# A change to a kernel

A Trainium2 kernel in raw Bass. Each change is traced through the code before it is run; then its result is given, and at the end why.

## The inputs

From the reference program:

~~~python
D_MODEL = 1024
BATCH = 1
SEQ = 1024
DEPTH = 2
NORM_EPS = 1e-6
D_FF = 4 * D_MODEL
QBLK = 128
NEG_INF = -1e30
FORCE_SCORE = 1e4
NUM_BUCKETS = 32
MAX_DISTANCE = 1024
LRU_WIDTH = D_MODEL // 2
LRU_BLOCKS = 8
LRU_BLOCK_DIM = LRU_WIDTH // LRU_BLOCKS
CONV_WIDTH = 4
LRU_C = 8.0
MLA_HEADS = 8
MLA_NOPE = 64
MLA_ROPE = 32
MLA_QK = MLA_NOPE + MLA_ROPE
MLA_V = 64
MLA_Q_RANK = 384
MLA_KV_RANK = 256
ROPE_THETA = 10000.0
HY_SPLITS = (LRU_WIDTH, LRU_WIDTH, MLA_Q_RANK, MLA_KV_RANK, MLA_ROPE)
HY_IN = sum(HY_SPLITS)
HY_OUT = LRU_WIDTH + MLA_HEADS * MLA_V
NSA_HEADS = 16
NSA_GROUPS = 2
NSA_HPG = NSA_HEADS // NSA_GROUPS
NSA_DK = 64
NSA_DV = 64
NSA_KV = NSA_GROUPS * NSA_DK
CMP_BLOCK = 32
CMP_STRIDE = 16
CMP_HIDDEN = 256
SLC_BLOCK = 64
SLC_TOPN = 8
WINDOW = 512
NSA_SPLITS = (NSA_HEADS * NSA_DK,) + (NSA_KV,) * 6 + (3 * NSA_HEADS,)
NSA_IN = sum(NSA_SPLITS)
NSA_OUT = NSA_HEADS * NSA_DV
N_EVEN = (DEPTH + 1) // 2
N_ODD = DEPTH // 2
~~~

The reference program's inputs, by name, type and shape:

~~~text
x: float32 [1, 1024, 1024]
rel_bias: float32 [32, 16]
norm_mix: float32 [2, 1024]
norm_mlp: float32 [2, 1024]
mlp_w1: float32 [2, 1024, 4096]
mlp_w2: float32 [2, 4096, 1024]
hy_w_in: float32 [1, 1024, 1696]
lru_conv_w: float32 [1, 4, 512]
lru_conv_b: float32 [1, 512]
lru_wa: float32 [1, 8, 64, 64]
lru_ba: float32 [1, 8, 64]
lru_wx: float32 [1, 8, 64, 64]
lru_bx: float32 [1, 8, 64]
lru_lambda: float32 [1, 512]
mla_q_norm: float32 [1, 384]
mla_kv_norm: float32 [1, 256]
mla_w_uq: float32 [1, 384, 768]
mla_w_ukv: float32 [1, 256, 1024]
mla_qn_q: float32 [1, 96]
mla_qn_k: float32 [1, 96]
hy_w_out: float32 [1, 1024, 1024]
nsa_w_in: float32 [1, 1024, 1840]
nsa_cmp_pos_k: float32 [1, 32, 64]
nsa_cmp_w1_k: float32 [1, 2048, 256]
nsa_cmp_w2_k: float32 [1, 256, 64]
nsa_cmp_pos_v: float32 [1, 32, 64]
nsa_cmp_w1_v: float32 [1, 2048, 256]
nsa_cmp_w2_v: float32 [1, 256, 64]
nsa_q_norm: float32 [1, 64]
nsa_k_norm: float32 [1, 3, 64]
nsa_w_out: float32 [1, 1024, 1024]
~~~

## The kernel

This version passes the check below. Parts that the changes do not touch are left out, as marked.

~~~python
from contextlib import ExitStack
import concourse.bass as bass
from concourse import mybir
F32 = mybir.dt.float32
F32R = mybir.dt.float32r
ALU = mybir.AluOpType
ACT = mybir.ActivationFunctionType
AX = mybir.AxisListType.X
P = 128
S = 1024
D = 1024
NT = S // P
KC = D // P
HALF = 512
# ... lines 15 to 50 left out
N_UP = 14
N_DOWN = 14
N_W = N_UP + N_DOWN
# ... lines 54 to 64 left out
def build_program(nc, xT, pieces, cst, sel, prm, gatew, relx, onehot, w1c, w2c, blkind, out):
    ctx = ExitStack()
    with ctx:
        base = (nc.sbuf_base + 63) // 64 * 64
        A0, A_W = 0, 14848
        B0 = A0 + A_W
        W0 = B0 + 16384
        G0 = W0 + 16384
        C0 = G0 + 4096
        def at(name, word, shape, dt=F32):
            return nc.alloc_sbuf_tensor_at(name, shape, dt, offset=base + 4 * word)
# ... lines 76 to 79 left out
        ps = ctx.enter_context(nc.psum_tensor("ps", [P, 8, HALF], F32))
# ... lines 81 to 111 left out
        hid_hi = [at("hid_hi0", A0 + 8192, [P, 4, HALF], F32R), at("hid_hi1", G0, [P, 4, HALF], F32R)]
        hid_lo = [at("hid_lo0", A0 + 10240, [P, 4, HALF], F32R), at("hid_lo1", G0 + 2048, [P, 4, HALF], F32R)]
        xsq = at("xsq", G0, [P, 2, S])
        xacc = at("xacc", G0 + 2048, [P, S])
        xrs = at("xrs", A0 + 10240, [P, S])
        xdiag = at("xdiag", A0 + 8192, [P, NT, P])
        NA, ND, NU, NQ = ([at("%s%d" % (n, k), o, [P] + shape) for k, o in enumerate((o1, o2))]
                          for n, o1, o2, shape in (("nah", G0, A0 + 13312, [HALF]), ("ndh", G0 + 512, A0 + 13824, [4, P]),
                                                   ("nuh", G0 + 1024, A0 + 8192, [2, HALF]),
                                                   ("nqh", G0 + 2048, A0 + 12288, [2, HALF])))
        U_hi = at("U_hi", B0, [P, KC, S], F32R)
        U_lo = at("U_lo", B0 + 8192, [P, KC, S], F32R)
        W_hi = at("W_hi", W0, [P, 4, PIECE], F32R)
        W_lo = at("W_lo", W0 + 8192, [P, 4, PIECE], F32R)
        W_hi0 = at("W_hi0", B0 + 14336, [P, PIECE], F32R)
        U_lo2 = at("U_lo2", A0 + 8192, [P, 2, S], F32R)
        W_raw = at("W_raw", W0 + 8192, [P, 4, PIECE])
        RING = [A0 + 8192 + 1024 * i for i in range(4)] + [G0 + 1024 * i for i in range(3)]
        RH = [at("RH%d" % i, o, [P, HALF], F32R) for i, o in enumerate(RING)]
        RL = [at("RL%d" % i, o + HALF, [P, HALF], F32R) for i, o in enumerate(RING)]
        RT = [at("RT%d" % i, o + HALF, [P, HALF]) for i, o in enumerate(RING)]
        RAW = [at("RAW%d" % k, o, [P, 4, HALF]) for k, o in enumerate((A0 + 12288, W0 + 6144))]
# ... lines 134 to 144 stand in the diff
        RHC = at("RHC", W0 + 13824, [P, HALF])
        U_raw = at("U_raw", B0 + 8192, [P, KC, S])
        U_rawh = at("U_rawh", B0, [P, KC, S])
        oh = at("oh", A0 + 11264, [33, ES_N + EW_N + 1120])
        esb = at("esb", A0 + 5120, [NH, ES_N + EW_N + 1120])
        rel = at("rel", A0 + 14336, [33, NH])
        lr = at("lr", A0, [P, LC, S])
        xg = at("xg", A0 + 4096, [P, LC, S])
        krope = at("krope", A0 + 8192, [32, S])
        kvlat = at("kvlat", A0 + 9216, [P, KVC, S])
        qlat = at("qlat", A0 + 11264, [P, QRC, S])
        gw = at("gw", A0 + 9216, [P, 2, LC, P])
        LX, LA, LI = ([at("%s%d" % (n, k), o + 1024 * j, [P, S]) for k, o in enumerate((G0, A0 + 4096))]
                      for j, n in enumerate(("xc", "lra", "lri")))
        lsq = at("lsq", G0 + 3072, [P, 2, HALF])
        lacc = at("lacc", A0 + 7168, [P, S])
        kr = at("kr", A0 + 14336, [P, NT, ROPE])
        krt = at("krt", A0 + 14592, [P, NT, ROPE])
        Q = at("Q", A0 + 4096, [P, NT, MH, MQK])
        K = at("K", B0, [P, NT, MH, MQK])
        V = at("V", B0 + 6144, [P, NT, MH * MV])
        kvl_hi = at("kvl_hi", G0, [P, KVC, S], F32R)
        kvl_lo = at("kvl_lo", G0 + 2048, [P, KVC, S], F32R)
# ... lines 168 to 173 left out
        MX = [at("MX%d" % k, o, [P, S]) for k, o in enumerate([G0 + 1024 * k for k in range(4)] + [W0 + 1024 * k for k in range(3)])]
        MT = [at("MT%d" % k, o, [P, S]) for k, o in enumerate((W0 + 3072, W0 + 9216, W0 + 10240, W0 + 11264))]
# ... lines 176 to 180 left out
        T4 = at("T4", G0, [P, 4, S])
        SQR = at("SQR", A0 + 14336, [P, 2, 2 * P])
        SQQ = at("SQQ", G0, [P, 2, HALF])
        W1C = [at("W1C%d" % k, W0 + 4096 + 8192 * (k % 2) + 2048 * (k // 2), [P, 8, CMP_HID]) for k in range(4)]
        TP = at("TP", A0 + 12288, [P, NG, 16, NCMP])
        HCT = at("HCT", G0 + 2048, [P, 4, 2, NCMP])
        W2C = at("W2C", G0 + 2560, [P, 2, 2, DK])
        CTMP = at("CTMP", G0 + 2816, [NCMP, NG, DK])
        GT = at("GT", G0 + 3072, [GATES, S])
# ... lines 190 to 194 left out
        MT16 = [at("MT16_%d" % k, o, [NSEL, S]) for k, o in enumerate((A0 + 13056, W0 + 12288))]
# ... lines 196 to 206 left out
        PT = [at("PT%d" % k, o, [P, S]) for k, o in enumerate((G0 + 3072, A0 + 12288, A0 + 13312, B0 + 14848))]
        PX = [at("PX%d" % k, o, [P, S]) for k, o in enumerate([W0 + 1024 * k for k in range(4)] + [G0 + 1024 * k for k in range(3)])]
        PTC = [at("PTC%d" % k, o, [NCMP, S]) for k, o in enumerate((W0 + 12288, G0 + 2048))]
# ... lines 210 to 214 left out
        STQ = at("STQ", G0, [P, 2, NT, 2, DK])
        PC = [at("PC%d" % k, o, [P, NT, NCMP]) for k, o in enumerate([W0 + 12288 + 2432 + 504 * k for k in range(3)]
                                                                     + [B0 + 14848, B0 + 14848 + 504])]
        PACC = at("PACC", G0 + 3072, [P, NG, NT, NCMP])
# ... lines 219 to 223 left out
        hm_d = dram("hm_d", [P, KC, S])
        hid_d = dram("hid_d", [N_UP, P, 7, HALF])
# ... lines 226 to 235 left out
        X_PARTS = ((0, 1), (1, 2), (2, 4), (4, 6), (6, 8))
        x_in = [sem("x_in%d" % k) for k in range(len(X_PARTS))]
# ... lines 238 to 241 left out
        waited = sem("register_waited")
# ... lines 243 to 247 left out
        sp_dve, sp_act = sem("softplus_dve"), sem("softplus_act")
# ... lines 249 to 252 left out
        m_rope, m_krope, m_up, m_upev = sem("krope_T"), sem("krope_in_K"), sem("up_ready"), sem("up_evac")
# ... lines 254 to 260 left out
        up_ready, up_free, sq_ok, hh, hl, dn_ready, dn_free = (
            sem("mlp_" + x) for x in "up_ready up_free sq hid_hi hid_lo down_ready down_free".split())
        class Again:
            def __init__(self, sem, base):
                self.sem, self.base = sem, base
            def at(self, n):
                return self.sem, self.base + n
        s_raw = Again(l_cv, 12)
        s_shi = Again(l_conv, 4)
        s_slo = Again(l_gate, 8)
        u_add = Again(l_sig, 8)
        u_hi = Again(l_tanh, 4)
        u_lod = Again(l_exp, 4)
        u_lop = Again(l_ix, 4)
        f_up = Again(l_aa, 4)
        f_copy = Again(l_t2, 4)
        f_hid = Again(l_mult, 4)
        f_relu = Again(l_b, 8)
        sq21 = Again(l_scan, 4)
        f_dn = Again(l_done, 4)
        f_ev = Again(m_g, 5)
        f_res = Again(m_hi, 5)
        q_hi = Again(m_lo, 5)
# ... lines 284 to 289 stand in the diff
        f_out = [Again(cst_in, 16), Again(ones_ok, 1)]
        q_in = [Again(b_ready, 7), Again(b_evac, 7)]
        out_done = sem("out_done")
        w_in, t4_in, ki_in = sem("cmp_w_in"), sem("cmp_T4_in"), sem("block_rows_in")
        c_tp, c_mm, c_gelu, c_out, c_sm, c_sd, c_gate = (
            sem("cmp_" + x) for x in "TP mm gelu out small sd gate".split())
        gd_in = sem("gains_in")
        k_sc, k_tr, k_hi, k_lo, k_cp, k_zero = (sem("nsa_k_" + x) for x in "scaled tr hi lo copied zero".split())
        q_zero = sem("q_rows_zero")
        cb_in = sem("cb_in")
        t_st, t_tr, t_hi, t_lo = (sem("q_" + x) for x in "staged T hi lo".split())
        t_sv = [sem("q_saved0"), sem("q_saved1")]
        e_qk, e_add, e_max, e_sub, e_exp, e_norm, e_acc, e_gated, e_tp, e_tpev, e_pv, e_o = (
            sem("c_" + x) for x in "qk add max sub exp norm acc gated tp tpev pv o".split())
        i_tp, i_tpev, i_mm, i_dve, i_mtr, i_mtrev, i_sv = (
            sem("imp_" + x) for x in "tp tpev mm dve mtr mtrev saved".split())
        a_in = [sem("head_q_in0"), sem("head_q_in1")]
        r_in = [sem("head_bias_in0"), sem("head_bias_in1")]
        x_qk, x_max, x_exp, x_ri, x_nm, x_t, x_cpa, x_cpv, x_pv, x_ev = (
            sem("attn_" + x) for x in "qk max exp rinv gated T copy_act copy_dve pv out".split())
        block = ctx.enter_context(nc.Block())
        MLP_UNITS = 2
        T0, T1 = slice(0, HALF), slice(HALF, S)
        U_SIDE = (((U_hi[:, 0:4, T0]), (U_lo[:, 0:4, T0])), (SH[0], SL[0]), (SH[1], SL[1]),
                  (U_hi[:, 4:8, T0], U_lo[:, 4:8, T0]), (SH[2], SL[2]), (U_hi[:, 0:4, T1], U_lo[:, 0:4, T1]),
                  (U_hi[:, 4:8, T1], U_lo[:, 4:8, T1]))
        def sub_tile(b, i):
            if b == 2:
                c, t = ((0, T1), (1, T1), (2, T1), (3, T1), (6, T0), (7, T0), (4, T1))[i]
                return U_hi[:, c, t], U_lo[:, c, t]
            if i in (0, 1, 6):
                c = (2 * i if i < 2 else 4) + b
                return U_hi[:, c, T0], U_lo[:, c, T0]
            k, c = (i - 2) // 2, (i - 2) % 2 * 2 + b
# ... lines 324 to 337 stand in the diff
            if q == 2:
                return f_up.at(7 * (14 * L + 14))
# ... lines 340 to 346 stand in the diff
        def unit_ready(L, n, i):
# ... lines 348 to 354 stand in the diff
            return RAW[n % 2][:, q, :].rearrange("p (k c) -> p k c", k=2)
        def ring(t, n):
            return t[:].rearrange("p (k c) -> p k c", k=4 if n < N_UP else 2)
        def units_in(L, n):
            return 16 * (14 * L + n // 2 + 1) + 16 * sum(m >= N_UP and m % 2 == n % 2 for m in range(n + 1)) + 16 * 7 * L
        def dram_piece(p):
            return p if p < P_IN1 else p - 4 + MLP_PIECES
        U_BANKS = ((4, 5, 6), (0, 1, 2))
        PROD_BANK = (0, 2, 0, 1, 0, 2, 0)
        D_BANKS = ((2, 3), (0, 1))
        def down_bank(d, i):
            return (D_BANKS[d % 2], (4, 5), (6, 7))[PROD_BANK[i]]
        EV = ((1, 2), (3, 4), (5, 6), (7, 7), (8, 9), (10, 10), (11, 11))
        def index(k, half):
            return 2 * k - 1 + half
        def out_bank(n):
            return n % 8 if n % 8 < 4 else 4 + n % 2
        def bank_user(n):
            return max(m for m in range(-1, n) if m < 0 or out_bank(m) == out_bank(n))
        Z1_BANKS = (0, 1, 2, 4, 5, 6, 7)
        def word(i):
# ... lines 376 to 399 left out
        M_NO = {x: n for n, x in enumerate(M_SEQ)}
# ... lines 401 to 445 left out
        def mlp_pe(pe, first_units, mm3, piece_read, pieces_read_now, sum_squares, spread, p0, layer):
            n0 = MLP_UNITS * layer
# ... lines 448 to 451 left out
            def up(n, s):
                for m in range(4):
                    if s == 0 and m % 2 == 0:
                        pe.wait_ge(ready, n * 2 + (p0 + 1 + m // 2))
                    pe.wait_ge(up_free, (n + n0) * 4 + m + 1)
# ... lines 457 to 460 left out
                    last.then_inc(up_ready, 1)
                    if s == 1 and m % 2 == 1:
                        piece_read()
            def down(n, s):
                pe.wait_ge(hl, (n + n0) * 4 + 6)
                for dc in range(KC):
# ... lines 467 to 477 left out
                    if n == MLP_UNITS - 1 and layer == 0 and dc == 0:
                        sum_squares(2, 0)
                    if n == MLP_UNITS - 1 and layer == 0 and dc == 2:
                        spread(2, 0)
            def fast_up(u):
                gu = N_UP * layer + u
                for i in range(7):
# ... lines 485 to 488 left out
                    if u == 1 and i == 0:
                        pe.wait_ge(up_free, 8 * layer + 12)
                    if i == 0 and u >= 2:
                        pe.wait_ge(*f_relu.at(gu - 1))
                    elif i == 1 and u >= 2:
                        pe.wait_ge(*f_hid.at(10 * (gu - 2) + 5))
                    elif i == 2:
                        pe.wait_ge(*f_copy.at(3 * gu + 1))
                    elif i == 3 and u >= 2:
                        pe.wait_ge(*f_hid.at(10 * (gu - 2) + 1))
                    elif i == 4:
                        pe.wait_ge(*f_copy.at(3 * gu + 3))
                    elif i == 6:
# ... lines 502 to 506 left out
                    last.then_inc(f_up.sem, 1)
            def fast_down(d):
                gd, n = N_DOWN * layer + d, N_UP + d
                for i in range(7):
                    pe.wait_ge(*unit_ready(layer, n, i))
                    if d % 2 == 0:
                        pe.wait_ge(*q_lo.at(sub_no(layer, d + 1, i)))
# ... lines 514 to 519 left out
                    elif i == 1 and d:
                        pe.wait_ge(*f_ev.at(11 * (gd - 1) + 10))
                    elif i == 3 and d:
# ... lines 523 to 527 left out
                            w = slice(k * 256 + m * P, k * 256 + (m + 1) * P)
                            a_hi, a_lo = sub_tile((d // 2 * 2 + k) % 3, i)
                            last = mm3(ps[:, down_bank(d, i)[m], :], RH[i][:, w], RL[i][:, w], a_hi, a_lo,
                                       k == 0 and i in (0, 1, 3), k == 1, i not in (0, 1, 3))
                        last.then_inc(f_dn.sem, 1)
            def up_bank(m):
                def operands(kc):
                    return (ps[:, m, :], *up_weights(m, kc), U_hi[:, kc, 0:HALF], U_lo[:, kc, 0:HALF])
                return operands
            pe.wait_ge(ready, p0 + 2)
            pe.wait_ge(up_free, 4 * n0 + 4)
            first_units([up_bank(m) for m in range(4)], up_ready, n_lo, KC * index(k, 0),
                        {1: lambda: sum_squares(k, 1), 3: lambda: spread(k, 1)})
            pe.wait_ge(n_lo, KC * (index(k, 1) + 1))
            up(1, 1)
            for u in range(N_UP):
                fast_up(u)
            for d in range(N_DOWN):
                fast_down(d)
            pe.wait_ge(*f_ev.at(11 * N_DOWN * (layer + 1)))
            down(0, 0)
            down(1, 1)
# ... lines 550 to 561 stand in the diff
                    act.wait_ge(used, P_MLP0 + 1 + (P_MLP1 - P_MLP0) * L)
                if j == 3:
                    act.wait_ge(up_ready, (1 + MLP_UNITS * L) * 4 + 4)
                src = (H[:, 4:8, T1], H[:, 0:4, T0], H[:, 0:4, T1], H[:, 4:8, T0])[j]
                A(SH[j][:] if j < 3 else U_hi[:, 0:4, T1], src, ACT.Copy).then_inc(s_shi.sem, 1)
            def unit_high(n, i):
                w = N_W * L + n
                if i == 0:
                    act.wait_ge(*u_in[n % 2].at(units_in(L, n)))
                if i in (1, 2, 4, 6):
                    act.wait_ge(*u_add.at(4 * w + (1, 3, 2, 4)[(1, 2, 4, 6).index(i)]))
                act.wait_ge(*ring_free(L, n, i))
                src = ring(RT[i], n) if i in (1, 2) else quarter(n, (B11, None, None, B21, B12, B22, B11)[i])
                A(ring(RH[i], n), src, ACT.Copy).then_inc(u_hi.sem, 1)
            def put_aside(u, j):
                gu = N_UP * L + u
                act.wait_ge(*f_up.at(7 * gu + j + 1))
                if u:
                    act.wait_ge(*f_hid.at(10 * (gu - 1) + (1, 3, 5)[j]))
                A((CX, CW, CY)[j][:], ps[:, U_BANKS[u % 2][(0, 2, 0)[j]], :], ACT.Copy).then_inc(f_copy.sem, 1)
            def hidden_last(u):
                gu = N_UP * L + u
                act.wait_ge(*f_up.at(7 * gu + 7))
                if u:
                    act.wait_ge(*f_hid.at(10 * (gu - 1) + 8))
                A(H21[:], ps[:, U_BANKS[u % 2][0], :], ACT.Relu).then_inc(f_relu.sem, 1)
                act.wait_ge(*f_relu.at(gu + 1))
                A(H21[:], H21[:], ACT.Square).then_inc(sq21.sem, 1)
            def sub_high(q, i):
                if q == 0:
                    act.wait_ge(*f_hid.at(10 * (14 * L + 11) + 10))
                elif q == 1:
                    act.wait_ge(*f_hid.at(10 * (14 * L + 12) + 10))
                else:
# ... lines 596 to 625 stand in the diff
                    unit_high(N_UP + d + 1, i)
                    if d + 2 < N_DOWN:
                        sub_high(d + 2, i)
            for j in range(2):
                act.wait_ge(*p_in.at(64 * (L + 1)))
                A(U_hi[:, 4 * j:4 * j + 4, T1], U_raw[:, 4 * j:4 * j + 4, T1], ACT.Copy).then_inc(split_hi, 1)
            for s in range(2):
                act.wait_ge(*f_dn.at(14 * (14 * L + 13) + (8, 14)[s]))
                for m in range(4):
                    A(hid_hi[s][:, m, :], PHR[s][:, m, :], ACT.Copy).then_inc(hh, 1)
        def mlp_dve(dve, sum_first, norm_steps, layer):
            V_ = nc.vector
            n0 = MLP_UNITS * layer
            L = layer
            def comb_sum(j):
                A11, A12, A21, A22 = H[:, 0:4, T0], H[:, 4:8, T0], H[:, 0:4, T1], H[:, 4:8, T1]
                o, x, y, op = ((A22, A21, A22, ALU.add), (A21, A11, A21, ALU.subtract), (A11, A22, A11, ALU.subtract),
                               (A12, A12, A11, ALU.subtract))[j]
                dve.wait_ge(n_lo, KC * (index(2 * L + 1, 1) + 1))
                if j:
                    dve.wait_ge(*s_raw.at(4 * L + j))
                V_.tensor_tensor(o, x, y, op).then_inc(s_raw.sem, 1)
            def comb_low(j):
                dve.wait_ge(*s_shi.at(4 * L + j + 1))
                src = (H[:, 4:8, T1], H[:, 0:4, T0], H[:, 0:4, T1], H[:, 4:8, T0])[j]
                hi, lo = (SH[j][:], SL[j][:]) if j < 3 else (U_hi[:, 0:4, T1], U_lo[:, 0:4, T1])
                V_.tensor_tensor(lo, src, hi.bitcast(F32), ALU.subtract).then_inc(s_slo.sem, 1)
            def unit_low(n, i):
                w = N_W * L + n
                dve.wait_ge(*u_hi.at(7 * w + i + 1))
                if i == 2:
                    dve.wait_ge(*u_add.at(4 * w + 4))
                src = ring(RT[i], n) if i in (1, 2) else quarter(n, (B11, None, None, B21, B12)[i])
                V_.tensor_tensor(ring(RL[i], n), src, ring(RH[i], n).bitcast(F32),
# ... lines 660 to 678 stand in the diff
                V_.tensor_tensor(t[4], t[0], H21[:], ALU.subtract).then_inc(f_hid.sem, 1)
                dve.wait_ge(*f_hid.at(10 * gu + 7))
                V_.tensor_tensor(t[2], t[1], t[0], ALU.subtract).then_inc(f_hid.sem, 1)
                dve.wait_ge(*f_hid.at(10 * gu + 9))
                V_.tensor_tensor(t[5], t[3], t[2], ALU.subtract).then_inc(f_hid.sem, 1)
            def sub_low(q, i):
                dve.wait_ge(*q_hi.at(sub_no(L, q, i)))
                hi, lo = sub_tile(q % 3, i)
                V_.tensor_tensor(lo, sub_raw(q, i), hi.bitcast(F32), ALU.subtract).then_inc(q_lo.sem, 1)
            def collect(d, i):
                gd = N_DOWN * L + d
                c0, c1 = (4 if i in (1, 2, 4, 5) else 0) + 2 * (d % 2), T1 if i in (1, 4, 6) else T0
                b = down_bank(d, i)
                first = d == 0 and i in (0, 1, 2, 6)
                if i in (0, 1, 2, 4):
                    for m in range(2):
                        o = H[:, c0 + m, c1]
                        dve.wait_ge(*f_dn.at(14 * gd + 2 * i + m + 1))
                        if i == 4:
                            dve.wait_ge(*f_ev.at(11 * gd + EV[1][m]))
                        elif d >= 2:
                            dve.wait_ge(*f_ev.at(11 * (gd - 2) + EV[(3, 4, 5)[i]][m]))
                        if first:
                            V_.tensor_copy(o, ps[:, b[m], :]).then_inc(f_ev.sem, 1)
                        else:
                            V_.tensor_tensor(o, o, ps[:, b[m], :], ALU.add).then_inc(f_ev.sem, 1)
                    return
                o = H[:, c0:c0 + 2, c1]
                dve.wait_ge(*f_dn.at(14 * gd + 2 * i + 2))
                if i < 6:
                    dve.wait_ge(*f_ev.at(11 * gd + (2 if i == 3 else 6)))
                elif d >= 2:
                    dve.wait_ge(*f_ev.at(11 * (gd - 2) + 11))
                if first:
                    V_.tensor_copy(o, ps[:, b[0]:b[0] + 2, :]).then_inc(f_ev.sem, 1)
                else:
# ... lines 715 to 721 stand in the diff
                dve.wait_ge(hh, 8 * L + 4 * s + m + 1)
                V_.tensor_tensor(hid_lo[s][:, m, :], PHR[s][:, m, :], hid_hi[s][:, m, :].bitcast(F32), ALU.subtract
                                 ).then_inc(hl, 1)
            comb_sum(0)
            comb_sum(1)
            comb_sum(2)
# ... lines 728 to 767 stand in the diff
                    if 1 <= i <= 5 and d + 1 < N_DOWN:
                        unit_low(N_UP + d + 1, i - 1)
                    if i and d + 2 < N_DOWN:
                        sub_low(d + 2, i - 1)
                    if i == 3 and d in (1, 3, 5, 7):
                        add_residual(d // 2)
                    if d == N_DOWN - 1 and i in (4, 5):
                        hidden(0, 2 * (i - 4))
                        hidden(0, 2 * (i - 4) + 1)
                if d + 2 < N_DOWN:
                    sub_low(d + 2, 6)
            for m in range(4):
                hidden(1, m)
            def add_one(n, s, dc):
                cols = slice(s * HALF, (s + 1) * HALF)
                dve.wait_ge(dn_ready, (n + n0) * 8 + dc + 2)
                dve.wait_ge(dn_free, (n + n0) * 8 + dc + 4)
                V_.tensor_tensor(H[:, dc, cols], H[:, dc, cols], ps[:, 4 + dc % 4, :], ALU.add
                                 ).then_inc(dn_free, 1)
            def add(n, s, sum_first=None):
                for dc in range(KC):
# ... lines 789 to 792 left out
            add(MLP_UNITS - 2, 0, None if layer else sum_first)
            if layer:
                add(MLP_UNITS - 1, 1)
            else:
                norm_steps(2, G_MIX1, lambda dc: add_one(MLP_UNITS - 1, 1, dc))
        def mlp_pool(pool, split_one, layer):
# ... lines 799 to 815 left out
            def unit_low(n, i):
                w = N_W * L + n
                pool.wait_ge(*u_hi.at(7 * w + i + 1))
                G_.tensor_tensor(ring(RL[i], n), quarter(n, (B22, B11)[i - 5]), ring(RH[i], n).bitcast(F32), ALU.subtract
                                 ).then_inc(u_lop.sem, 1)
            for n in range(N_W):
                unit_sums(n)
                for i in range(5, 7):
                    unit_low(n, i)
# ... lines 825 to 829 left out
        def mlp_sp(sp, load, layer):
            L = layer
            p0 = (P_MLP0, P_MLP1)[L]
            dma = nc.sync.dma_start
            def spill(half, c):
                cols = (T0, T1)[half]
                sp.wait_ge(o_added, 16 * L + 8 * half + c + 1)
                dma(hm_d[:, c, cols], H[:, c, cols]).then_inc(s_spill.sem, 16)
            def load_plain(j):
                sp.wait_ge(used, p0 + j - 3)
                dma(W_raw[:, (p0 + j) % 4, :], pieces[M_PIECE[L] + 2 * j]).then_inc(loaded[(p0 + j) % 4], 16)
            def load_unit(n):
                if n >= 2:
                    sp.wait_ge(*u_lod.at(5 * (N_W * L + n - 1)))
                    sp.wait_ge(*u_lop.at(2 * (N_W * L + n - 1)))
                if n < N_UP:
                    dma(RAW8[n % 2][:], pieces[M_PIECE[L] + 4 + 2 * n].rearrange("p (k c) -> p k c", k=KC)).then_inc(u_in[n % 2].sem, 16)
                    return
                d = n - N_UP
                for k in range(2):
                    src = pieces[M_PIECE[L] + 5 + 2 * SUB_ORDER[d // 2 * 2 + k]].rearrange("p (q j c) -> p q j c", q=4, j=2)
                    dma(RAW[n % 2][:, :, k * 256:(k + 1) * 256], src[:, :, d % 2, :]).then_inc(u_in[n % 2].sem, 16)
            def store_plain(s, m):
                sp.wait_ge(sq_ok, (s + MLP_UNITS * L) * 4 + m + 1)
# ... lines 854 to 867 stand in the diff
                else:
                    dma(RHC[:], src[:, 0, :]).then_inc(q_in[1].sem, 16)
                    dma(U_rawh[:, 5:8, T1], src[:, 1:4, :]).then_inc(q_in[1].sem, 16)
                    dma(U_raw[:, 5:8, T1], src[:, 4:7, :]).then_inc(q_in[1].sem, 16)
# ... lines 872 to 878 stand in the diff
            spill(1, 0)
            spill(1, 1)
            load_plain(0)
            spill(1, 2)
            spill(1, 3)
            load_plain(1)
            for c in range(4, KC):
                spill(1, c)
            sp.wait_ge(x_lo, KC + L * KC)
            load_unit(0)
            for m in range(4):
                store_plain(0, m)
            sp.wait_ge(*p_out.at(128 * L + 64))
            for m in range(4):
                store_plain(1, m)
            sp.wait_ge(used, p0 + 2)
            load_unit(1)
            for u in range(N_UP):
                load_unit(u + 2)
# ... lines 898 to 907 stand in the diff
            load_residual(0)
            load_residual(1)
            for d in range(N_DOWN):
                if d and N_UP + d + 2 < N_W:
                    load_unit(N_UP + d + 2)
                if d == 3:
                    load_residual(2)
                if d == 5:
                    load_residual(3)
                if d + 4 < N_DOWN:
                    load_sub(d + 4)
            sp.wait_ge(*q_lo.at(98 * (L + 1)))
            sp.wait_ge(*f_dn.at(14 * (14 * L + 12)))
            for j in range(2):
                dma(U_raw[:, 4 * j:4 * j + 4, T1], pieces[M_PIECE[L] + 1 + 2 * j].rearrange("p (c n) -> p c n", c=4)).then_inc(p_in.sem, 16)
            sp.wait_ge(*p_out.at(128 * (L + 1)))
            for s in range(2):
                dma(PHR[s][:], hp_d[s]).then_inc(p_in.sem, 16)
        SP_COUNT = 27
        Z0 = 28
        ZE = 28
# ... lines 929 to 940 left out
        def _(sp):
# ... lines 942 to 947 left out
            for p, piece in enumerate((0, 1, 4, 5, 6, 2, 3, 7, 8, 9, 10, 11)):
                if p >= 4:
                    sp.wait_ge(used, p - 3)
                if p == 1:
                    for k in (2, 3, 4):
                        c0, c1 = X_PARTS[k]
                        if k < 4:
                            sp.wait_ge(x_in[k - 2], 16)
                        nc.sync.dma_start(H[:, c0:c1, :], xT[:, c0:c1, :]).then_inc(x_in[k], 16)
# ... lines 957 to 962 left out
                    for k in (2, 4):
                        sp.wait_ge(x_in[k], 16)
# ... lines 965 to 1247 left out
        def _(pe):
# ... lines 1249 to 1339 left out
            def z0_chunk(c):
# ... lines 1341 to 1344 left out
                for half, b, ks in project_cols(0, p, c % 2, lambda h: (2 * c + h) % 4, m_):
                    pe.wait_ge(*z0_freed(2 * c + half - 4))
                    for kc, (wh, wl, uh, ul) in enumerate(ks):
# ... lines 1348 to 1398 left out
            for t in range(NT):
                for j in range(2):
# ... lines 1401 to 1403 left out
                    elif n >= 4:
                        pe.wait_ge(*z0_freed(20 + n))
                    elif n >= 2:
# ... lines 1407 to 1469 left out
            def m_weigh(s):
# ... lines 1471 to 1473 left out
                elif s % NT == 0:
# ... lines 1475 to 1547 left out
            pe.wait_ge(dn_free, 4 + 8 * MLP_UNITS - 3)
            first_units([z1_unit(t, P_IN1, t) for t in range(4)], z_ready, n_lo, KC * index(2, 0),
                        {2: lambda: sum_squares(2, 1), 7: lambda: spread(2, 1)})
            pe.wait_ge(dn_free, 4 + 8 * MLP_UNITS)
            first_units([z1_unit(t, P_IN1, t) for t in range(4, 7)], z_ready, n_lo, KC * index(2, 1))
            n = 7
            for p in (P_IN1, P_IN1 + 2, P_KC1, P_KV1, P_GATE1):
                pair = p not in (P_KC1, P_GATE1)
                pe.wait_ge(ready, p + 1 + pair)
                if p == P_KC1:
                    for c in range(2):
                        for half, b, ks in project_cols(0, p, c, lambda h: Z1_BANKS[(n + h) % 7]):
                            pe.wait_ge(z_evac, n + half - 6 + ZE)
                            for kc, (wh, wl, uh, ul) in enumerate(ks):
# ... lines 1562 to 1564 left out
                elif p == P_GATE1:
                    for half, b, ks in project_cols(0, p, 0, lambda h: Z1_BANKS[(n + h) % 7], GATES):
                        pe.wait_ge(z_evac, n + half - 6 + ZE)
                        for kc, (wh, wl, uh, ul) in enumerate(ks):
# ... lines 1569 to 1758 left out
            def weigh_p(s):
# ... lines 1760 to 1764 left out
                elif s == 0:
# ... lines 1766 to 1788 left out
        def _(act):
            A = nc.scalar.activation
            act.sem_inc(up_free, 4)
            act.dma_start(pr[:], prm[:, :]).then_inc(const_in, 16)
            for k in range(2):
                c0, c1 = X_PARTS[k]
                act.dma_start(H[:, c0:c1, :], xT[:, c0:c1, :]).then_inc(x_in[k], 16)
            def square(k, half, c):
                q = index(k, half)
                if k == 2:
                    act.wait_ge(dn_free, 4 + 8 * (MLP_UNITS - 2 + half) + c + 1)
                    act.wait_ge(hl, 4 * MLP_UNITS + 2)
# ... lines 1801 to 1804 left out
                elif half:
                    act.wait_ge(n_acc, 7 * q)
                A(NQ[k == 2][:, c % 2, :], H[:, c, half * HALF:(half + 1) * HALF], ACT.Square).then_inc(n_sq, 1)
# ... lines 1808 to 1816 left out
            def norm(k):
# ... lines 1818 to 1822 left out
                if k == 2:
                    act.wait_ge(dn_free, 4 + 8 * MLP_UNITS)
# ... lines 1825 to 1827 left out
            A(sm[:, 4:8], sm[:, 0:4], ACT.Exp, scale=-1.0).then_inc(sp_act, 1)
            for c in range(KC):
                for k in range(len(X_PARTS)):
                    if X_PARTS[k][0] == c:
                        act.wait_ge(x_in[k], 16)
# ... lines 1833 to 1835 left out
                A(xsq[:, c % 2, :], H[:, c, :], ACT.Square).then_inc(n_sq, 1)
# ... lines 1837 to 1857 left out
            def z0_out(c):
                for half in range(2):
# ... lines 1860 to 1863 left out
                    if c < 9:
# ... lines 1865 to 1868 left out
                        elif c == 7:
                            act.wait_ge(m_ssq, 1)
                        elif c == 8:
                            act.wait_ge(m_acc, half + 3)
                        act.wait_ge(z_evac, n - 7)
                        A(lacc[:, cols] if c in (4, 7) else lsq[:, half, :], z, ACT.Square).then_inc(m_sq, 1)
                    elif c == 9:
# ... lines 1876 to 1939 left out
            for t in range(NT):
# ... lines 1941 to 1944 left out
                A(hsq[:, t % 2, :], bank(b), ACT.Square, scale=rsd[:, 8 + t:9 + t]).then_inc(h_sq, 1)
# ... lines 1946 to 1950 left out
            def query_square(j, t):
                n = 2 * NT + NT * j + t
                act.wait_ge(h_red, n - NT - 1)
                if j == 0:
                    A(hsq[:, t % 2, 0:384], ps[:, (n + 4) % 8, 0:384], ACT.Square, scale=rsd[:, t:t + 1]).then_inc(h_sq, 1)
                else:
                    act.wait_ge(m_upev, n + 1)
                    A(hsq[:, t % 2, 0:384].rearrange("p (h d) -> p h d", h=4), Q[:, t, 4:8, :], ACT.Square).then_inc(h_sq, 1)
# ... lines 1959 to 2046 left out
            for p in (P_IN1, P_IN1 + 2, P_KC1, P_KV1, P_GATE1):
                for t in range(4 if p == P_KC1 else 2 if p == P_GATE1 else NT):
                    act.wait_ge(z_ready, n + 1 + Z0)
                    b = Z1_BANKS[n % 7]
                    if p < P_KC1:
                        if n >= 2:
                            act.wait_ge(h_red, n - 1 + HD0)
                        A(SQQ[:, n % 2, :], bank(b), ACT.Square).then_inc(h_sq, 1)
                        c0 = (p - P_IN1) * COLS
                        A(ZQ[:, t, c0:c0 + HALF], bank(b), ACT.Copy).then_inc(z_evac, 1)
                    elif p == P_KC1:
                        A(KCV[:, t // 2, t % 2 * HALF:(t % 2 + 1) * HALF], ps[:, b, :], ACT.Copy).then_inc(z_evac, 1)
                    elif p == P_KV1:
                        first = (0, 1) if word(p) < word(p + 1) else (1, 0)
                        act.wait_ge(h_red, n - 4 - 1 + HD0)
                        A(SQR[:, t % 2, :].rearrange("p (j n) -> p j n", j=2), bank(b).rearrange("p (j n) -> p j n", j=2)[:, :, 0:P],
                          ACT.Square).then_inc(h_sq, 1)
# ... lines 2064 to 2179 left out
            act.dma_start(H[:, 4:8, :], h_d[:, 4:8, :]).then_inc(x_in[0], 16)
            norm(3)
            mlp_act(act, 1)
            for half in range(2):
                for dc in range(KC):
                    act.wait_ge(dn_free, 4 + 8 * (2 * MLP_UNITS - 2 + half) + dc + 1)
# ... lines 2186 to 2189 left out
        def _(dve):
# ... lines 2191 to 2221 left out
            def scaled(k, half, g0, c):
# ... lines 2223 to 2227 left out
                elif k != 2:
# ... lines 2229 to 2278 left out
            def softplus(part):
# ... lines 2280 to 2284 left out
                if part == 0:
                    dve.wait_ge(sp_act, 1)
# ... lines 2287 to 2304 left out
            for c in range(KC):
# ... lines 2306 to 2313 left out
                elif c:
# ... lines 2315 to 2449 left out
            def q_finish(k, part):
# ... lines 2451 to 2465 left out
                elif part == 1:
# ... lines 2467 to 2470 left out
                elif part == 2:
# ... lines 2472 to 2474 left out
                elif part == 3:
# ... lines 2476 to 2539 left out
            for s in range(M_STEP):
# ... lines 2541 to 2558 left out
                elif s < 9:
# ... lines 2560 to 2564 left out
                for c in {M_STEP - 3: K_ORDER[0:1], M_STEP - 2: K_ORDER[1:2], M_STEP - 1: K_ORDER[2:4]}.get(s, ()):
# ... lines 2566 to 2570 left out
            def add_out(k, n):
# ... lines 2572 to 2575 left out
                elif c < 4:
                    dve.wait_ge(h_in, 48)
                else:
                    dve.wait_ge(x_in[0], 32)
# ... lines 2580 to 2780 left out
def layouts(inp):
# ... lines 2782 to 2869 left out
    for j, x in enumerate((a["nsa_cmp_pos_k"][0], a["nsa_cmp_pos_v"][0])):
        prm[:, G_POS + 16 * j:G_POS + 16 * (j + 1)] = x.reshape(16, 2 * DK).T
    gatew = np.zeros((P, 2, LC, P), f)
    for j, x in enumerate((a["lru_wa"][0], a["lru_wx"][0])):
# ... lines 2874 to 2894 left out
~~~

## The check

Each version is built for the chip and then run in the instruction-level simulator with its race detector on. The run must end, and the outputs must be finite and agree with the reference within bounds. A version can fail by a data race, a semaphore race, a deadlock, NaN or inf, wrong values, a read of memory that it has not written, or a refusal by the build. The simulator fills memory that was never written with NaN and refuses most reads of bytes that still belong to an earlier tile. The race detector takes semaphore waits and drains, with what follows from them, as order. Queue order serves between TensorE's matmuls and transposes, except in the row-tile case below; on another engine it does not order a compute instruction's write after an earlier compute instruction's read, whatever the distance. It also counts as data races, when nothing orders them, two engines on one PSUM bank and 32-partition quadrant, reads included; two matmuls from different row tiles of one tiling mode into one bank and quadrant; and two Pool instructions in which different Q7 cores both read or both write the same 16 partitions, the cores being counted from each operand's start partition. A wait on an engine's compute instruction covers its earlier compute instructions. Most reads of SBUF or PSUM bytes last written under another tensor's name are refused, padding included.

## Change 1, to the kernel above

~~~diff
--- before.py
+++ after.py
@@ -134,11 +134,13 @@
         RAW8 = [at("RAW8_%d" % k, o, [P, KC, COLS]) for k, o in enumerate((A0 + 12288, W0 + 6144))]
         SH = [at("SH%d" % k, W0 + 2048 * k, [P, 4, HALF], F32R) for k in range(3)]
         SL = [at("SL%d" % k, W0 + 8192 + 2048 * k, [P, 4, HALF], F32R) for k in range(3)]
-        HO = [at("HO%d" % k, A0 + 3584 * k, [P, 7, HALF]) for k in range(2)]
+        HOA = [at("HOA%d" % k, A0 + 2048 * k, [P, 4, HALF]) for k in range(2)]
+        HOB = [at("HOB%d" % k, A0 + 4096 + 2048 * k, [P, 3, HALF]) for k in range(2)]
+        HO = [[HOA[k][:, i, :] if i < 4 else HOB[k][:, i - 4, :] for i in range(7)] for k in range(2)]
         CX, CW, CY, H21 = [at(n, W0 + 14336 + 512 * k, [P, HALF]) for k, n in enumerate(("CX", "CW", "CY", "H21"))]
         RES = [at("RES%d" % k, W0 + 14336 + 1024 * k, [P, S]) for k in range(2)]
         PH = [[at("PH%d_%d" % (h, m), o, [P, HALF]) for m, o in enumerate(x)]
-              for h, x in enumerate(([A0 + 8192 + 1024 * m for m in range(4)], [G0 + 1024 * m for m in range(4)]))]
+              for h, x in enumerate(([A0 + 8192 + 1024 * m for m in range(4)], [G0 + 3072, G0 + 3584, A0 + 14336, G0 + 2048]))]
         PHR = [at("PHR%d" % h, o, [P, 4, HALF]) for h, o in enumerate((W0 + 4096, W0 + 12288))]
         RHA = at("RHA", W0 + 4096, [P, 4, HALF])
         RHB = at("RHB", W0 + 12288, [P, 3, HALF])
@@ -284,6 +286,7 @@
         q_lo = Again(m_rs, 1)
         s_spill = Again(x_in[1], 16)
         f_back = Again(x_in[2], 16)
+        r_back = Again(x_in[0], 16)
         p_out = Again(x_in[3], 16)
         p_in = Again(x_in[4], 16)
         u_in = [Again(oh_in, 32), Again(gw_in, 16)]
@@ -324,14 +327,14 @@
             return SH[k][:, c, :], SL[k][:, c, :]
         def sub_raw(q, i):
             if q < 2:
-                return HO[1 - q][:, i, :]
+                return HO[1 - q][i]
             if q % 2 == 0:
                 return RHA[:, i, :] if i < 4 else RHB[:, i - 4, :]
             if i == 0:
                 return RHC[:]
             return (U_rawh, U_raw)[(i - 1) // 3][:, 5 + (i - 1) % 3, T1]
         def sub_no(L, q, i):
-            return 98 * L + (2 * i + q + 1 if q < 2 else 7 * q + i + 1)
+            return 98 * L + 7 * q + i + 1
         def sub_free(L, q, i):
             if q < 2:
                 return f_up.at(7 * (14 * L + 13) + (1, 1, 2, 2, 3, 3, 4)[i])
@@ -340,7 +343,7 @@
             return f_dn.at(14 * (14 * L + 2 * ((q - 3) // 2) + 1) + 2 * i + 2)
         def ring_free(L, n, i):
             if n == 0:
-                return p_out.at(128 * L + 64 * (i // 4 + 1))
+                return p_out.at(128 * L + 64 * (i // 6 + 1))
             if n <= N_UP:
                 return f_up.at(7 * (14 * L + n - 1) + i + 1)
             return f_dn.at(14 * (14 * L + n - 15) + 2 * i + 2)
@@ -348,7 +351,7 @@
             w = N_W * L + n
             return u_lod.at(5 * w + i + 1) if i < 5 else u_lop.at(2 * w + i - 4)
         def stored(L, u):
-            return f_out[u % 2].at(16 * (6 * L + (5 if u == 13 else u // 2) + 1))
+            return f_out[u % 2].at(32 * (6 * L + (5 if u == 13 else u // 2) + 1))
         def quarter(n, q):
             if n < N_UP:
                 return RAW8[n % 2][:, q // 2 * 4:q // 2 * 4 + 4, q % 2 * P:(q % 2 + 1) * P]
@@ -550,12 +553,15 @@
         def mlp_act(act, layer):
             A = nc.scalar.activation
             L = layer
+            def plain_relu(s, m):
+                act.wait_ge(up_ready, (s + MLP_UNITS * L) * 4 + m + 1)
+                A(PH[s][m][:], ps[:, m, :], ACT.Relu).then_inc(up_free, 1)
+            def plain_square(s, m):
+                act.wait_ge(up_free, (s + MLP_UNITS * L) * 4 + m + 5)
+                A(PH[s][m][:], PH[s][m][:], ACT.Square).then_inc(sq_ok, 1)
             def plain_hidden(s, m):
-                c = (s + MLP_UNITS * L) * 4 + m
-                act.wait_ge(up_ready, c + 1)
-                A(PH[s][m][:], ps[:, m, :], ACT.Relu).then_inc(up_free, 1)
-                act.wait_ge(up_free, c + 5)
-                A(PH[s][m][:], PH[s][m][:], ACT.Square).then_inc(sq_ok, 1)
+                plain_relu(s, m)
+                plain_square(s, m)
             def comb_high(j):
                 act.wait_ge(*s_raw.at(4 * L + (1, 3, 2, 4)[j]))
                 if j == 2:
@@ -596,30 +602,38 @@
                     act.wait_ge(*q_in[q % 2].at(16 * (2 + q % 2) * (6 * L + q // 2)))
                 act.wait_ge(*sub_free(L, q, i))
                 A(sub_tile(q % 3, i)[0], sub_raw(q, i), ACT.Copy).then_inc(q_hi.sem, 1)
+            for m in range(4):
+                plain_relu(0, m)
+            for m in range(4):
+                plain_square(0, m)
             comb_high(0)
             comb_high(1)
-            for m in range(4):
-                plain_hidden(0, m)
+            unit_high(0, 0)
             plain_hidden(1, 0)
-            for i in range(4):
-                unit_high(0, i)
+            unit_high(0, 1)
+            unit_high(0, 2)
             plain_hidden(1, 1)
             comb_high(2)
+            for i in range(3, 6):
+                unit_high(0, i)
             plain_hidden(1, 2)
             plain_hidden(1, 3)
             comb_high(3)
-            for i in range(4, 7):
-                unit_high(0, i)
+            unit_high(0, 6)
             for u in range(N_UP):
                 for i in range(7):
                     if i < 3:
                         put_aside(u, i)
                     if i == 6:
                         hidden_last(u)
+                    if u == N_UP - 1 and i < 3:
+                        sub_high(0, 2 * i)
+                        sub_high(0, 2 * i + 1)
                     unit_high(u + 1, i)
-                    if u == N_UP - 1:
-                        for x in {0: (0, 1), 1: (2, 3), 2: (4, 5), 3: (6,)}.get(i, ()):
-                            sub_high(0, x)
+                    if u == N_UP - 1 and i >= 3:
+                        if i == 3:
+                            sub_high(0, 6)
+                        for x in ((0, 1), (2, 3), (4, 5), (6,))[i - 3]:
                             sub_high(1, x)
             for d in range(N_DOWN - 1):
                 for i in range(7):
@@ -660,19 +674,19 @@
                                  ALU.subtract).then_inc(u_lod.sem, 1)
             def hidden_out(u, j):
                 gu = N_UP * L + u
-                o = HO[u % 2][:, (0, 6, 3)[j], :]
+                o = HO[u % 2][(0, 6, 3)[j]]
                 dve.wait_ge(*f_up.at(7 * gu + (4, 5, 6)[j]))
                 dve.wait_ge(*f_copy.at(3 * gu + (1, 2, 3)[j]))
                 if j == 0 and 2 <= u and u != 13:
                     dve.wait_ge(*stored(L, u - 2))
-                elif j == 0 and u == 13:
-                    dve.wait_ge(*q_lo.at(98 * L + 14))
+                elif j < 2 and u == 13:
+                    dve.wait_ge(*q_lo.at(98 * L + 6 + j))
                 V_.tensor_tensor(o, ps[:, U_BANKS[u % 2][(1, 0, 2)[j]], :], (CX, CW, CY)[j][:], ALU.add).then_inc(f_hid.sem, 1)
                 dve.wait_ge(*f_hid.at(10 * gu + 2 * j + 1))
                 V_.scalar_tensor_tensor(o, o, 0.0, o, ALU.max, ALU.mult).then_inc(f_hid.sem, 1)
             def hidden_sums(u):
                 gu = N_UP * L + u
-                t = [HO[u % 2][:, i, :] for i in range(7)]
+                t = HO[u % 2]
                 dve.wait_ge(*sq21.at(gu + 1))
                 dve.wait_ge(*f_hid.at(10 * gu + 6))
                 V_.tensor_tensor(t[1], H21[:], t[6], ALU.add).then_inc(f_hid.sem, 1)
@@ -715,7 +729,7 @@
                     V_.tensor_tensor(o, o, ps[:, b[0]:b[0] + 2, :], ALU.add).then_inc(f_ev.sem, 1)
             def add_residual(j):
                 c = (0, 1, 4, 5)[j]
-                dve.wait_ge(*f_back.at(96 * L + (64 if j < 2 else 96)))
+                dve.wait_ge(*r_back.at(64 * L + 32 * (j // 2 + 1)))
                 dve.wait_ge(*f_ev.at(11 * (14 * L + 2 * j + 1)))
                 V_.tensor_tensor(H[:, c, :], H[:, c, :], RES[j % 2][:], ALU.add).then_inc(f_res.sem, 1)
             def hidden(s, m):
@@ -728,40 +742,43 @@
             comb_low(0)
             comb_sum(3)
             comb_low(1)
-            for i in range(5):
+            for i in range(3):
                 unit_low(0, i)
             comb_low(2)
+            unit_low(0, 3)
+            unit_low(0, 4)
             comb_low(3)
             for u in range(N_UP):
                 unit_low(u + 1, 0)
                 if u:
                     hidden_sums(u - 1)
+                for i in range(3):
+                    if i:
+                        unit_low(u + 1, i)
+                    if u == N_UP - 1:
+                        sub_low(0, 2 * i)
+                        sub_low(0, 2 * i + 1)
+                hidden_out(u, 0)
                 if u == N_UP - 1:
-                    for i in range(2):
-                        sub_low(0, i)
-                        sub_low(1, i)
-                unit_low(u + 1, 1)
+                    sub_low(0, 6)
+                unit_low(u + 1, 3)
                 if u == N_UP - 1:
-                    for i in range(2, 4):
-                        sub_low(0, i)
-                        sub_low(1, i)
-                unit_low(u + 1, 2)
-                if u == N_UP - 1:
-                    for i in range(4, 7):
-                        sub_low(0, i)
-                        sub_low(1, i)
-                hidden_out(u, 0)
-                unit_low(u + 1, 3)
+                    sub_low(1, 0)
+                    sub_low(1, 1)
                 hidden_out(u, 1)
                 unit_low(u + 1, 4)
+                if u == N_UP - 1:
+                    sub_low(1, 2)
+                    sub_low(1, 3)
                 hidden_out(u, 2)
+            for i in range(4, 7):
+                sub_low(1, i)
+            hidden_sums(N_UP - 1)
+            dve.wait_ge(*q_lo.at(98 * L + 14))
             for d in range(N_DOWN):
                 for i in range(7):
-                    if d == 0 and i == 1:
-                        hidden_sums(N_UP - 1)
-                        dve.wait_ge(*stored(L, 13))
                     if d == 1 and i == 0:
-                        dve.wait_ge(*f_back.at(96 * L + 64))
+                        dve.wait_ge(*f_back.at(32 * (L + 1)))
                     if d in (2, 4, 6, 8) and i == 0:
                         dve.wait_ge(*f_res.at(4 * L + d // 2))
                     collect(d, i)
@@ -854,14 +871,15 @@
                 dma(hp_d[s, :, m, :], PH[s][m][:]).then_inc(p_out.sem, 16)
             def store_hidden(u):
                 sp.wait_ge(*f_hid.at(10 * (14 * L + u) + 10))
-                dma(hid_d[u], HO[u % 2][:]).then_inc(f_out[u % 2].sem, 16)
+                dma(hid_d[u][:, 0:4, :], HOA[u % 2][:]).then_inc(f_out[u % 2].sem, 16)
+                dma(hid_d[u][:, 4:7, :], HOB[u % 2][:]).then_inc(f_out[u % 2].sem, 16)
             def load_sub(q):
                 src = hid_d[SUB_ORDER[q]]
                 sp.wait_ge(*stored(L, SUB_ORDER[q]))
                 if q >= 4:
                     sp.wait_ge(*q_lo.at(sub_no(L, q - 2, 6)))
                 else:
-                    sp.wait_ge(*f_up.at(7 * (14 * L + 14)))
+                    sp.wait_ge(*f_up.at(7 * (14 * L + 13) + (5 if q == 2 else 7)))
                 if q % 2 == 0:
                     dma(RHA[:], src[:, 0:4, :]).then_inc(q_in[0].sem, 16)
                     dma(RHB[:], src[:, 4:7, :]).then_inc(q_in[0].sem, 16)
@@ -872,7 +890,7 @@
             def load_residual(j):
                 if j >= 2:
                     sp.wait_ge(*f_res.at(4 * L + j - 1))
-                dma(RES[j % 2][:], hm_d[:, (0, 1, 4, 5)[j], :]).then_inc(f_back.sem, 16)
+                dma(RES[j % 2][:], hm_d[:, (0, 1, 4, 5)[j], :]).then_inc(r_back.sem, 16)
             for c in range(KC):
                 spill(0, c)
             sp.wait_ge(*s_spill.at(128 * (2 * L + 1)))
@@ -898,10 +916,9 @@
                 if u and u - 1 < 11:
                     store_hidden(u - 1)
             load_sub(2)
+            load_unit(N_UP + 2)
+            store_hidden(13)
             load_sub(3)
-            store_hidden(13)
-            load_unit(N_UP + 2)
-            sp.wait_ge(*q_lo.at(sub_no(L, 1, 6)))
             sp.wait_ge(*stored(L, 13))
             for c in (2, 6):
                 dma(H[:, c:c + 2, :], hm_d[:, c:c + 2, :]).then_inc(f_back.sem, 16)
~~~

### Trace

1. The hunks, in order.
 - HO becomes HOA (A0+0, A0+2048, 2048 words each) and HOB (A0+4096, A0+6144, 1536 words each). PH[1] moves to G0+3072, G0+3584, A0+14336, G0+2048.
 - A new counter `r_back = Again(x_in[0], 16)`.
 - `sub_raw` and `sub_no` indexing. `ring_free` for n=0 uses i//6. `stored` counts 32 per unit.
 - ACT: plain ReLUs and squares are split and moved ahead; the unit 0 highs and sub highs are reordered.
 - DVE: `hidden_out` waits, the residual wait on `r_back`, the order of lows and sub lows, and `hidden_sums(13)` before the down loop.
 - SP: two stores per hidden unit, `load_sub(2)` at f_up +5, residual loads on `r_back`, a new order after the up loop, and one q_lo wait removed.

2. Do the new HO tiles meet live H data? The phase layout has H with chunk c at A0+1024c (its declaration is left out; HO already overlaid this area). HO[0][6] is A0+5120..5632, chunk 5 T0, read by `comb_high(3)` and `comb_low(3)`. At u=0, `unit_low(1, 0)` waits u_hi for unit 1, which covers ACT's `comb_high(3)`. The second operation of `hidden_out(0,0)` waits f_hid 1, a DVE increment after `comb_low(3)`, and a wait on an engine's compute instruction covers its earlier compute instructions. The write of index 6 follows that, so it is ordered.

3. Does PH[1] meet the ring? RH/RL[4] are G0..1024, [5] G0+1024..2048, [6] G0+2048..3072. Only PH[1][3] at G0+2048 overlaps, with ring 6. `ring_free` gives 64 for i=0..5 and 128 for i=6. PH[0] lies under rings 0..3 and its four stores count 64. Norm scratch at G0 is covered by s_raw, which follows the last n_lo. A0+14336..14848 lies past RAW8[0], which ends at A0+14336; other printed users (rel, kr, krt, SQR) belong to other phases.

4. Can the ReLU split stall? `plain_relu(0,m)` waits up_ready m+1 and raises up_free from 4 to 8; `plain_square(0,m)` waits m+5. PE needs up_free 5..8 for `up(1,1)`. These counts agree, and PE's first units need nothing from the moved combs.

5. Sub order at u=13. ACT emits q=0 items 0..6, then q=1 items 0..6. DVE does (0,0..5), (0,6), (1,0..3), (1,4..6). With `sub_no` = 7q+i+1 the values are 1..14 in order. `hidden_out(13,0)` writes HO[1][0] after q_lo 6; j=1 writes index 6 after q_lo 7; j=2 writes index 3, read by item 4. PE's d=0, i=0 waits 8, which includes all of q=0. All consistent.

6. Stores and SP order. Two DMAs add 32; the last even store (u=10) and u=13 both reach 192 over their base. `load_sub(2)` writes W0+4096..6144 and W0+12288..13824, the area of SH[2]/SL[2], which is operand 4; f_up +5 frees it. `load_sub(3)` keeps +7. `load_unit(16)` waits on unit 14's lows, which precede `hidden_sums(13)`, so no cycle arises. The reloads of H chunks 2,3,6,7 lie over HO[1] only and follow `stored(L, 13)`. DVE's q_lo 14 wait protects HO[0] before `collect(0, ...)` writes chunks 0,1,4,5. This closes the removed q_lo wait.

7. f_back: two H loads per layer make 32, and the wait is `32 * (L + 1)`. This matches on x_in[2].

8. r_back: who else uses x_in[0]? The start does `act.dma_start(H[:, c0:c1, :], xT...)` with `x_in[k]`, k=0, giving 16. Layer 0's four residual loads take it to 80; the waits are 16+32=48 and 16+64=80, correct. But ACT also has `act.dma_start(H[:, 4:8, :], h_d[:, 4:8, :]).then_inc(x_in[0], 16)` just before `norm(3)` and `mlp_act(act, 1)`, and `add_out` has `dve.wait_ge(x_in[0], 32)` for c≥4. That 32 was 16 from the start plus 16 from this load.

9. Followed with numbers. After layer 0 the semaphore is 80. The load takes it to 96. DVE's wait for 32 is met at 80, before the load has landed or even been issued. `add_out` then works on H[:, 4:8, :] while the h_d DMA writes it. Is there another order? ACT issues the DMA, but issue is not completion; the Trainium skill's DMA page says only the full completion increment shows that data has landed. The other visible wait there, `h_in` 48, serves c<4. The head of `add_out` is left out, but the printed branch has no other wait for this load.

10. Second consequence: in layer 1, `add_residual(0)` waits 16+64+32=112. The count stands at 96 with the h_d load in, so 112 needs only 16 more from two residual DMAs of 16 each. RES[0] can be read before it has landed. The skill's DMA page gives the same hazard for two DMAs in flight on one semaphore.

11. Weighing: layout, ring and sub reordering close. The reused x_in[0] breaks first in layer 1's output add, where a stale count satisfies the DVE wait and H chunks 4..7 are touched by DVE and DMA with nothing between. This holds on every schedule. A semaphore report over the 112 wait would come later. The forecast is a data race on H.

Verdict before the run: it fails with a data race (chance of passing: 5 in 100).

### Result

The version failed with a data race.

~~~text
RaceCondition: Single-core race (core 0)
READ(H_68) without proper synchronization with prior op WRITE(H_68) that updates x_in0 to 96, but this READ only waited on x_in0 >= 80. The prior op is SDMA packets on HWDGE queue of Activation (qActDynamicHW) engines 0,1,2,3,4,5,6,7,8,9,10,11,12,13,14,15 (#10 on engine 0).
Prior Instruction I-21749 : ACT DMACopy out=[dt.float32@H_68_set+4096:[[8192, 128], [1, 4096]]] in=[dt.float32@h_d_set+4096:[[8192, 128], [1, 4096]]] queue=qActDynamicHW mode=Copy oob_is_err=True cce_op=AluOpType.bypass single_packet=False ant_dge_precooked=True  update:S[x_in0]+=16
Current Instruction I-27551 : DVE TensorTensor wait:S[x_in0]>=32 out=[dt.float32@H_68_set+4096:[[8192, 128], [1, 512]]] in=[dt.float32@H_68_set+4096:[[8192, 128], [1, 512]], dt.float32@ps_set+2048:[[4096, 128], [1, 512]]] op=AluOpType.add  update:S[oproj_added]++1
~~~

## Trying a fix

Step 9 found this fault: the DVE TensorTensor with `S[x_in0]>=32` is met at 80 by layer 0's residual loads, whereas the ACT load of H completes at 96. Both stale counts need the new totals: 96 in `add_out`, and step 10's 112 becomes 128.

~~~diff
--- before.py
+++ after.py
@@ -730,5 +730,5 @@
             def add_residual(j):
                 c = (0, 1, 4, 5)[j]
-                dve.wait_ge(*r_back.at(64 * L + 32 * (j // 2 + 1)))
+                dve.wait_ge(*r_back.at(80 * L + 32 * (j // 2 + 1)))
                 dve.wait_ge(*f_ev.at(11 * (14 * L + 2 * j + 1)))
                 V_.tensor_tensor(H[:, c, :], H[:, c, :], RES[j % 2][:], ALU.add).then_inc(f_res.sem, 1)
@@ -2594,5 +2594,5 @@
                     dve.wait_ge(h_in, 48)
                 else:
-                    dve.wait_ge(x_in[0], 32)
+                    dve.wait_ge(x_in[0], 96)
                 V_.tensor_tensor(H[:, c, cols], H[:, c, cols], ps[:, out_bank(n), :], ALU.add).then_inc(o_added, 1)
             for n in range(8):
~~~

The totals on x_in[0] become 16, then 80 after layer 0, 96 after the `h_d` load, then 128 and 160. Each wait names one of these, so none is met early or left short. Layer 1's residual loads likely follow the output add through `o_added`. The remaining risk is a left-out wait on x_in[0], or a layer 1 fault that the stopped run did not reach; layer 0's equal schedule makes that small. Chance of passing: 88 in 100.

The patched version passed the check.

The patch changes three counts, not two: layer 1's later residual wait, 144 in the change, becomes 160. They were tested together and none alone, and nothing was run on a chip. The patch cures the fault: `add_out` now needs the `h_d` load, and each of layer 1's residual waits, 128 and 160, needs both loads of its pair. The try's list of totals leaves out 48, layer 0's first residual wait; that wait needs the first two residual loads, because `load_residual(2)` waits on `f_res`. It adds no other order and gives up nothing of the change. That layer 1's residual loads follow the output add can be read from the printed lines: in `mlp_sp` the `spill` calls, which wait on `o_added`, come before `load_residual`, and `add_out` raises `o_added`. Whether there is a further wait on `x_in[0]` rests on left-out lines; the pass shows no fault there.

## Why change 1 failed

The deciding rule comes from the Trainium skill's DMA page: a count on the load's semaphore that other DMAs' increments can meet without the load does not show landed data. Before the change the residual loads counted on `f_back`, so the output add's wait could not be met without the `h_d` load. A chip has no order here either, and could add to stale bytes or have its sum overwritten (not run).

The trace in hindsight. The forecast was right, and by the real cause; steps 8 and 9 decided it. Step 5 has a slip where it has index 3 read by item 4: counted from 0, as that step counts its items, `sub_raw(0, 3)` makes it item 3, whose `q_lo` value is 4. The waits for 6 and 7 cover it either way.

Step 9 rested partly on the left-out head of `add_out`; the result settles that no other wait protects the read. Step 10's second fault, 112 reachable with one residual load's worth of increments, was not run. The patched version lacks it: there the matching wait is 16 + 80 + 32 = 128, which from 96 needs both loads. Step 11's later semaphore report was also not run.

To carry over. When a change moves increments onto a reused semaphore, list every other increment and wait on it through the end of the program, and check that each wait still needs the DMA or instruction it guards.
